# A change to a kernel

A Trainium2 kernel in raw Bass. Each change is traced through the code before it is run; then its result is given, and at the end why.

## The inputs

From the reference program:

~~~python
D_MODEL = 1024
BATCH = 1
SEQ = 512
DEPTH = 1
MEM_LEN = 256
N_MIXERS = 4
GROUP_WIDTH = D_MODEL // N_MIXERS
N_HEADS = 4
HEAD_DIM = GROUP_WIDTH // N_HEADS
GLA_KEY_DIM = HEAD_DIM // 2
GLA_LOWRANK = 16
GLA_GATE_NORM = 16.0
GDN_CONV = 4
CHUNK = 64
ROPE_BASE = 10000.0
XATTN_HEADS = 4
XATTN_HEAD_DIM = D_MODEL // XATTN_HEADS
D_FF = 2816
FFN_CONV = 3
EPS = 1e-6
IN_SPLITS = (
    GROUP_WIDTH, GROUP_WIDTH, GROUP_WIDTH, GROUP_WIDTH,
    GROUP_WIDTH, GROUP_WIDTH, GROUP_WIDTH, N_HEADS, N_HEADS, GROUP_WIDTH,
    N_HEADS * GLA_KEY_DIM, N_HEADS * GLA_KEY_DIM, GROUP_WIDTH, GLA_LOWRANK, GROUP_WIDTH,
    GROUP_WIDTH, GROUP_WIDTH, GROUP_WIDTH, GROUP_WIDTH,
)
IN_WIDTH = sum(IN_SPLITS)
DEPTH_2 = 2
RNN_WIDTH = 1024
RNN_BLOCKS = 16
RNN_CONV = 4
LRU_C = 8.0
NSA_HEADS = 16
NSA_KV_HEADS = 4
HEAD_DIM_2 = 64
GQA_REP = NSA_HEADS // NSA_KV_HEADS
CMP_BLOCK = 32
CMP_STRIDE = 16
CMP_HIDDEN = 128
SLC_BLOCK = 64
SLC_TOPK = 4
WINDOW = 256
Q_CHUNK = 64
SC_CONV = 3
def setup_inputs(seed=0):
    out = dict(first_inputs(seed))
    for name, value in second_inputs(seed + 1).items():
        if name != "x":
            out[name + "_2"] = value
    return out
def setup_inputs(seed=0):
    import zlib
    import numpy as np
    out = dict(_drawn_inputs(seed))
    spreads = {}
    factors = {'gdn_norm_w': 6.518,
     'gla_gk_bias': 8.0,
     'gla_norm_w': 6.05,
     'hgrn_norm_w': 5.979,
     'xattn_norm_w': 8.0,
     'mem_norm_w': 8.0,
     'norm_ffn_post_2': 3.081,
     'lru_b_r_2': 8.0,
     'lru_b_i_2': 7.516,
     'cmp_pe_k_2': 32.809,
     'cmp_pe_v_2': 8.0,
     'sc_conv_b_2': 6.023,
     'ffn_conv_b_2': 3.478,
     'ffn_norm_w': 8.0}
    for name, (base, spread) in spreads.items():
        noise = np.random.default_rng([zlib.crc32(name.encode()), seed]).standard_normal(out[name].shape)
        drawn = base * np.exp(spread * noise) if base else spread * noise
        out[name] = __import__('jax').numpy.asarray(drawn.astype(out[name].dtype))
    for name, factor in factors.items():
        out[name] = (out[name] * factor).astype(out[name].dtype)
    return out
~~~

## The kernel

This version passes the check below. Parts that the changes do not touch are left out, as marked.

~~~python
from contextlib import ExitStack
import numpy as np
import concourse.bass as bass
from concourse import mybir
ALU = mybir.AluOpType
ACT = mybir.ActivationFunctionType
F32 = mybir.dt.float32
F32R = mybir.dt.float32r
U32 = mybir.dt.uint32
I32 = mybir.dt.int32
AX_X = mybir.AxisListType.X
P = 128
T = 512
D = 1024
KT = D // P
# ... lines 16 to 30 left out
SLOT_KT = 8
BANKS = 8
PRODUCT_BANKS = 4
ACT_ROUNDS = (13, 26)
PRODUCTS = {
    "mix_in": (31, 8), "mix_out": (8, 8),
    "mem_k": (8, 8), "mem_v": (8, 8),
    "att_q": (8, 8), "att_o": (8, 8),
# ... lines 39 to 48 left out
def packed(tables):
    tables = {k: np.ascontiguousarray(v, dtype=np.float32) for k, v in tables.items()}
    at, where = 0, {}
    for k, v in tables.items():
        where[k] = (at, at + v.shape[1])
        at += v.shape[1]
    return np.concatenate(list(tables.values()), axis=1), where
def constants():
    part = np.arange(P)
    tok = np.arange(T)
    c = both = {}
# ... lines 60 to 100 left out
    return packed(both), packed(first), packed(second)
# ... lines 102 to 114 left out
    def __init__(self, engine, semaphore):
        self.engine, self.semaphore, self.count = engine, semaphore, 0
    def __call__(self, instruction):
        self.count += 1
        instruction.then_inc(self.semaphore, 1)
        self.engine.wait_ge(self.semaphore, self.count)
class Stage:
# ... lines 122 to 153 stand in the diff
        self.nc, self.ctx, self.dram = nc, ctx, dram
        self.place, self.aliases = {}, {}
        self.psum = ctx.enter_context(nc.psum_tensor("psum", [P, BANKS, T], F32))
        self.weights_landed = [ctx.enter_context(nc.semaphore(f"weights_landed{s}")) for s in range(RING)]
        self.weights_used = ctx.enter_context(nc.semaphore("weights_used"))
        self.weights_rounded = ctx.enter_context(nc.semaphore("weights_rounded"))
        self.weights_rounded_act = ctx.enter_context(nc.semaphore("weights_rounded_act"))
# ... lines 161 to 165 left out
        self.tiles, self.first_tile, self.by_act = [], {}, []
        for name, (n_out, kt) in PRODUCTS.items():
            self.first_tile[name] = len(self.tiles)
# ... lines 169 to 171 left out
        first = self.first_tile["ab_in"]
        self.by_act = list(range(first + ACT_ROUNDS[0], first + ACT_ROUNDS[1]))
# ... lines 174 to 176 left out
    def next_stages(self):
        self.before_last.close()
        self.before_last, self.previous = self.stage_sems, self.in_use
        self.stage_sems, self.in_use = self.ctx.enter_context(ExitStack()), []
    def clear_previous(self, pool, past=None):
        for semaphore in self.previous if past is None else past:
            pool.sem_clear(semaphore)
# ... lines 184 to 191 left out
    def rounded(self, ap):
        tensor = ap.tensor
        if tensor.name not in self.aliases:
            self.aliases[tensor.name] = self.nc.alloc_sbuf_tensor_at(
                f"rounded_{tensor.name}", list(tensor.shape), F32R, offset=self.place[tensor.name])
        return bass.AP(tensor=self.aliases[tensor.name], offset=ap.offset, ap=ap.ap)
    def const(self, name):
        for table, where in self.tables:
# ... lines 200 to 214 left out
    def load_ahead(self, sp, name):
        first = self.first_tile[name]
        self.load_weights(sp, first + RING, first + PRODUCTS[name][0] * self.chunks(name) + RING)
    def product_done(self, name, j):
        return self.first_tile[name] + (j + 1) * self.chunks(name)
    def split_weights(self, dve, name, j):
        self.split_until(dve, min(self.first_tile[name] + (j + 1) * self.chunks(name) + 2,
                   self.first_tile[{"mix_in": "mix_out", "ab_in": "ab_out"}[name]]
                   if name in ("mix_in", "ab_in") else len(self.tiles)))
# ... lines 224 to 229 left out
    def split_until(self, dve, last):
        nc = self.nc
        for i in range(self.next_split, last):
            n = self.tiles[i][3]
            raw, high = self.ring[:, i % RING, 0:n, :], self.high[:, i % HIGH, 0:n, :]
            dve.wait_ge(self.weights_landed[i % RING], 16 * (i // RING + 1))
            if i in self.by_act:
                dve.wait_ge(self.weights_rounded_act, self.by_act.index(i) + 1)
            else:
                if i >= HIGH:
                    dve.wait_ge(self.weights_used, i - HIGH + 1)
                nc.vector.tensor_copy(self.rounded(high), raw).then_inc(self.weights_rounded, 1)
                dve.wait_ge(self.weights_rounded, i + 1 - sum(t < i for t in self.by_act))
            nc.vector.tensor_tensor(self.rounded(raw), raw, self.rounded(high), ALU.subtract).then_inc(self.weights_split, 1)
        self.next_split = max(last, self.next_split)
    def product(self, pe, name, rhs, width, evacuated, between=None, inputs_ready=None, lead=1, banks_free=None,
                beside=None, upto=None):
        n_out, kt = PRODUCTS[name]
        n_out = n_out if upto is None else upto
        first, chunks = self.first_tile[name], self.chunks(name)
        for k in range(kt if lead > 1 else 0):
            if inputs_ready is not None:
                pe.wait_ge(inputs_ready, k + 1)
            for j in range(lead):
                if k == 0:
                    if banks_free is not None:
                        pe.wait_ge(banks_free[0], banks_free[1] - PRODUCT_BANKS + j + 1)
                    pe.wait_ge(self.weights_split, first + j + 1)
                last = self.passes(self.psum[:, j % PRODUCT_BANKS, 0:width], first + j, k, rhs(k), k == 0, k == kt - 1)
                if k == kt - 1:
                    last.then_inc(self.weights_used, 1)
            if beside is not None:
                beside(k)
        for j in range(lead if lead > 1 else 0, n_out):
            if j >= PRODUCT_BANKS:
                pe.wait_ge(evacuated, j - PRODUCT_BANKS + 1)
            elif banks_free is not None:
                pe.wait_ge(banks_free[0], banks_free[1] - PRODUCT_BANKS + j + 1)
            out = self.psum[:, j % PRODUCT_BANKS, 0:width]
            for c in range(chunks):
                i = first + j * chunks + c
                pe.wait_ge(self.weights_split, i + 1)
                n = self.tiles[i][3]
                for k in range(n):
                    kk = c * SLOT_KT + k
                    if j == 0 and inputs_ready is not None:
                        pe.wait_ge(inputs_ready, kk + 1)
                    last = self.passes(out, i, k, rhs(kk), kk == 0, kk == kt - 1)
                last.then_inc(self.weights_used, 1)
            if between is not None:
                between(j)
# ... lines 281 to 287 left out
    def normed(self, kk):
        return self.n[:, kk, :], self.n_low[:, kk, :]
# ... lines 290 to 292 left out
def add_squares(k, pool, squared, added, width=T, tiles=KT):
    nc = k.nc
    for j in range(tiles):
        pool.wait_ge(squared, j + 1)
        sq, total = k.squares[:, j % 2, 0:width], k.sum_sq[:, 0:width]
        if j == 0:
            nc.gpsimd.tensor_copy(total, sq).then_inc(added, 1)
        else:
            pool.wait_ge(added, j)
            nc.gpsimd.tensor_tensor(total, total, sq, ALU.add).then_inc(added, 1)
class Root:
    def __init__(self, k, name, width=T):
        self.k, self.width = k, width
        self.summed, self.root, self.done = (k.sem(f"{name}_{s}") for s in ("summed", "root", "rstd"))
        self.bank, self.rstd = k.psum[:, BANKS - 1, 0:width], k.rstd[:, 0:width]
    def tensor(self):
        self.k.nc.tensor.matmul(self.bank, self.k.const("ones"), self.k.sum_sq[:, 0:self.width],
                                start=True, stop=True).then_inc(self.summed, 1)
    def vector(self, dve):
        dve.wait_ge(self.root, 1)
        self.k.nc.vector.reciprocal(self.rstd, self.rstd).then_inc(self.done, 1)
        dve.wait_ge(self.done, 1)
    def scalar(self, act):
        act.wait_ge(self.summed, 1)
        self.k.nc.scalar.activation(self.rstd, self.bank, ACT.Sqrt, bias=self.k.const("eps"), scale=1.0 / D
                                    ).then_inc(self.root, 1)
def load_root_table(k):
    k.nc.scalar.activation(k.roots[:, 0, 0:1], k.const("eps"), ACT.Sqrt)
def edge(k, name, before, first_gain, gain=None, shift=None, then=None, y=None):
    nc = k.nc
    squared, added, out = (before.signals[s] for s in ("squared", "added", "out"))
    summed, rooted, inverted, spread, renewed, resquared, counted, scaled, shifted, steps, done = (
        k.sem(f"{name}_{s}") for s in ("summed", "rooted", "inverted", "spread", "renewed", "resquared", "counted",
                                       "scaled", "shifted", "steps", "done"))
# ... lines 327 to 335 left out
    def tensor(pe):
        pe.wait_ge(added, KT - 1)
        for c in range(TT):
            nc.tensor.matmul(k.psum[:, SUMS + c, 0:P], k.sum_sq[:, c * P:(c + 1) * P], ones, start=True, stop=False)
        pe.wait_ge(squared, KT)
        for c in range(TT):
            last = nc.tensor.matmul(k.psum[:, SUMS + c, 0:P], k.squares[:, (KT - 1) % 2, c * P:(c + 1) * P],
                                    ones, start=False, stop=True)
        last.then_inc(summed, 1)
        spread_root(pe, 0)
        if gain is None:
            return
        pe.wait_ge(out, KT - 2)
        keep_busy(k, pe, 11)
        for j in range(KT):
            pe.wait_ge(resquared, j + 1)
            for c in range(TT):
                last = nc.tensor.matmul(k.psum[:, SUMS + c, P:2 * P], k.squares[:, j % 2, c * P:(c + 1) * P], ones,
                                        start=(j == 0), stop=(j == KT - 1))
            last.then_inc(counted, 1)
            if j < KT - 1:
                keep_busy(k, pe, 1)
        spread_root(pe, 1)
        keep_busy(k, pe, 8)
    def root(act, i):
        nc.scalar.activation(k.roots[:, i, :].unsqueeze(2), k.psum[:, SUMS:SUMS + TT, i * P:i * P + 1], ACT.Sqrt,
                             bias=k.const("eps"), scale=1.0 / D).then_inc(rooted, 1)
    def scalar(act):
        act.wait_ge(summed, 1)
        root(act, 0)
        if gain is None:
# ... lines 367 to 373 left out
        root(act, 1)
# ... lines 375 to 383 left out
    def vector(dve):
        link = Link(dve, steps)
        if then is not None:
            k.split_weights(dve, then, 0)
        rstd = invert(dve, 0)
        dve.wait_ge(out, KT)
        for j in range(KT):
            dst = k.h if y is None else y
            step = nc.vector.scalar_tensor_tensor(dst[:, j, :], dst[:, j, :], first_gain[:, j:j + 1], rstd,
                                                  ALU.mult, ALU.mult)
            if y is not None:
# ... lines 395 to 397 left out
        if gain is None:
            return
        rstd = invert(dve, 1)
        for j in range(KT + 1):
# ... lines 402 to 404 left out
            if j >= 1:
                dve.wait_ge(shifted, j)
                low = k.n_low[:, j - 1, :]
                nc.vector.scalar_tensor_tensor(k.rounded(low), low, shift[:, j - 1:j],
                                               k.rounded(k.n[:, j - 1, :]), ALU.add, ALU.subtract
                                               ).then_inc(done, 1)
    return Stage(tensor=tensor, scalar=scalar, vector=vector, renewed=renewed, done=done)
def double_edge(k, name, before, first_gain, gain, shift, then):
    nc = k.nc
    squared, added, squared_scaled, added_scaled, out = (before.signals[s] for s in (
        "squared", "added", "squared_scaled", "added_scaled", "out"))
    summed, rooted, inverted, spread, renewed, scaled, shifted, steps, done = (
        k.sem(f"{name}_{s}") for s in ("summed", "rooted", "inverted", "spread", "renewed", "scaled", "shifted",
                                       "steps", "done"))
# ... lines 419 to 428 left out
    def tensor(pe):
        last = (KT - 1) % 2
        pe.wait_ge(added, KT - 1)
        for c in range(TT):
            nc.tensor.matmul(k.psum[:, SUMS + c, 0:P], k.sum_sq[:, c * P:(c + 1) * P], ones, start=True, stop=False)
        pe.wait_ge(squared, KT)
        for c in range(TT):
            end = nc.tensor.matmul(k.psum[:, SUMS + c, 0:P], k.squares[:, last, c * P:(c + 1) * P], ones,
                                   start=False, stop=True)
        end.then_inc(summed, 1)
        pe.wait_ge(added_scaled, KT - 1)
        pe.wait_ge(squared_scaled, KT)
        for c in range(TT):
            nc.tensor.matmul(k.psum[:, SCALED, c * P:(c + 1) * P], k.rstd[:, c * P:(c + 1) * P], ones, start=True, stop=False)
            end = nc.tensor.matmul(k.psum[:, SCALED, c * P:(c + 1) * P], k.scaled_squares[:, last, c * P:(c + 1) * P], ones,
                                   start=False, stop=True)
        end.then_inc(summed, 1)
        spread_root(pe, 0)
        keep_busy(k, pe, 3)
        spread_root(pe, 1)
        keep_busy(k, pe, 8)
# ... lines 450 to 460 left out
    def vector(dve):
# ... lines 462 to 466 left out
        k.split_weights(dve, then, 0)
# ... lines 468 to 484 left out
        for j in range(KT + 1):
# ... lines 486 to 490 left out
            if j >= 1:
                dve.wait_ge(shifted, j)
                low = k.n_low[:, j - 1, :]
                nc.vector.scalar_tensor_tensor(k.rounded(low), low, shift[:, j - 1:j],
                                               k.rounded(k.n[:, j - 1, :]), ALU.add, ALU.subtract
                                               ).then_inc(done, 1)
    return Stage(tensor=tensor, scalar=scalar, vector=vector, renewed=renewed, done=done)
# ... lines 498 to 500 left out
def memory_norm(k):
    nc = k.nc
    loaded, high, squared, added, done = (k.sem("mem_" + s) for s in ("loaded", "high", "squared", "added", "done"))
# ... lines 504 to 507 left out
    def scalar(act):
        act.wait_ge(loaded, 16)
        for j in range(KT):
            nc.scalar.activation(k.rounded(k.mem_high[:, j, :]), k.mem[:, j, :], ACT.Identity,
                                 scale=gain[:, j:j + 1]).then_inc(high, 1)
            if j >= 2:
                act.wait_ge(added, j - 1)
            nc.scalar.activation(squares[j % 2], k.mem[:, j, :], ACT.Square).then_inc(squared, 1)
    def pool(pool):
        for j in range(KT):
            pool.wait_ge(squared, j + 1)
            if j == 0:
                nc.gpsimd.tensor_copy(k.mem_sum, squares[0]).then_inc(added, 1)
            else:
                pool.wait_ge(added, j)
                nc.gpsimd.tensor_tensor(k.mem_sum, k.mem_sum, squares[j % 2], ALU.add).then_inc(added, 1)
    def low_part(dve, j):
        dve.wait_ge(high, j + 1)
        nc.vector.scalar_tensor_tensor(k.rounded(k.mem_low[:, j, :]), k.mem[:, j, :], gain[:, j:j + 1],
                                       k.rounded(k.mem_high[:, j, :]), ALU.mult, ALU.subtract).then_inc(done, 1)
    return Stage(sync=sync, scalar=scalar, pool=pool, added=added, done=done, low_part=low_part)
def memory_projections(k, norm, before):
# ... lines 530 to 534 left out
    def source(kk):
        return k.mem_high[:, kk, :], k.mem_low[:, kk, :]
    def sync(sp):
        k.load_ahead(sp, "mem_k")
        k.load_ahead(sp, "mem_v")
    def tensor(pe):
        pe.wait_ge(norm.signals["added"], KT)
        nc.tensor.matmul(bank[:, 0:MEM], k.const("ones"), k.mem_sum, start=True, stop=True).then_inc(summed, 1)
        pe.wait_ge(norm.signals["done"], KT)
        k.product(pe, "mem_k", source, MEM, k_out, banks_free=(before.signals["out"], KT))
        pe.wait_ge(before.signals["added"], KT)
        pe.wait_ge(rooted, 1)
        nc.tensor.matmul(bank, k.const("ones"), k.sum_sq[:], start=True, stop=True).then_inc(att_summed, 1)
        k.product(pe, "mem_v", source, MEM, v_out, banks_free=(k_out, KT))
    def scalar(act):
        act.wait_ge(summed, 1)
        nc.scalar.activation(k.mem_rstd, bank[:, 0:MEM], ACT.Sqrt, bias=k.const("eps"), scale=1.0 / D
                             ).then_inc(rooted, 1)
# ... lines 553 to 559 stand in the diff
        for name, dst, out in (("mem_k", k.mem_k, k_out), ("mem_v", k.mem_vt, v_out)):
            for j in range(KT):
                k.split_weights(dve, name, j)
                dve.wait_ge(k.weights_used, k.product_done(name, j))
                nc.vector.tensor_tensor(dst[:, j, :], k.psum[:, j % PRODUCT_BANKS, 0:MEM], k.mem_rstd, ALU.mult
                                        ).then_inc(out, 1)
                if name == "mem_v" and j == 1:
                    dve.wait_ge(att_rooted, 1)
                    nc.vector.reciprocal(k.rstd, k.rstd).then_inc(att_inverted, 1)
    return Stage(sync, tensor, scalar, vector, out=v_out, att_inverted=att_inverted)
def attention(k, memory, before):
# ... lines 571 to 574 left out
    scored, maxed, risen, normed, probs_turned, probs_kept, mixed, moved, done, steps = (
        k.sem("xa_" + s) for s in ("scored", "maxed", "risen", "normed", "turned", "kept", "mixed", "moved", "done",
# ... lines 577 to 581 left out
    def tensor(pe):
        def turn_values():
            pe.wait_ge(memory.signals["out"], KT)
            pe.wait_ge(memory.signals["att_inverted"], 1)
# ... lines 586 to 590 left out
        def scores(u):
# ... lines 592 to 597 left out
            for h in range(2):
                for kk in range(2):
                    f = 2 * (2 * hp + h) + kk
                    last = nc.tensor.matmul(k.psum[:, 4 + u % 2, h * MEM:(h + 1) * MEM],
                                            k.z[:, f, i * P:(i + 1) * P], k.mem_k[:, f, :],
                                            start=(kk == 0), stop=(kk == 1))
            last.then_inc(scored, 1)
        def turn_probs(u):
            pe.wait_ge(normed, 2 * (u + 1))
# ... lines 607 to 612 left out
        def values(f):
# ... lines 614 to 617 left out
            last.then_inc(mixed, 1)
# ... lines 619 to 629 left out
        pe.wait_ge(before.signals["done"], KT)
        k.product(pe, name, k.normed, T, out, between=between, banks_free=(memory.signals["out"], KT))
# ... lines 632 to 646 left out
    def scalar(act):
# ... lines 648 to 661 left out
        def move(f):
            act.wait_ge(mixed, f + 1)
# ... lines 664 to 687 left out
    def vector(dve):
# ... lines 689 to 695 left out
        def norm(u):
# ... lines 697 to 699 left out
            for h in range(2):
                p = k.scratch[:, u % 4, h * MEM:(h + 1) * MEM]
                nc.vector.tensor_scalar(p, p, s[:, h:h + 1], None, ALU.mult).then_inc(normed, 1)
        def parts(f):
            dve.wait_ge(moved, f + 1)
            split(k, link, k.att_high[:, f, :], k.att_low[:, f, :]).then_inc(done, 1)
        dve.wait_ge(memory.signals["att_inverted"], 1)
        for j in range(KT):
            k.split_weights(dve, name, j)
# ... lines 709 to 714 left out
            if j == 5:
                norm(0)
                largest(2)
                largest(3)
            if j == 6:
                norm(1)
                norm(2)
        norm(3)
        largest(4)
        largest(5)
        norm(4)
        largest(6)
        norm(5)
        parts(0)
        largest(7)
        norm(6)
        parts(1)
        norm(7)
        for f in range(2, KT):
            parts(f)
    return Stage(sync, tensor, scalar, vector, done=done, moved=moved)
class Modulation:
    def __init__(self, k, name, first, n, per, tiles, cond, after=None):
        self.k, self.first, self.n, self.per, self.tiles, self.cond, self.after = k, first, n, per, tiles, cond, after
# ... lines 739 to 745 left out
    def load_beside(self, sp, name):
        k = self.k
        first, chunks = k.first_tile[name] + RING, k.chunks(name)
        sp.wait_ge(k.weights_used, k.first_tile[name])
        if self.after is not None:
# ... lines 751 to 771 left out
    def finish(self, dve):
# ... lines 773 to 777 left out
        for part in range(a // KT, b // KT):
            norm = {1: "mix_pre", 2: "mix_post", 4: "ffn_pre", 5: "ffn_post"}.get(part % 6)
            if norm is not None:
                m = mod_part(k, part // 6, part % 6)
                link(nc.vector.scalar_tensor_tensor(m, m, 1.0, k.vec(f"{norm}_{part // 6}"), ALU.add, ALU.mult))
def mixer_projection(k):
    nc = k.nc
    name, n_out = "mix_in", PRODUCTS["mix_in"][0]
    consts_landed, vecs_landed, late_landed = (k.sem(s + "_landed") for s in ("consts", "vecs", "late"))
    x_landed = [k.sem(f"x_landed{j}") for j in range(KT)]
    x_squared, x_added, x_rooted, x_inverted, x_high, x_done = (
        k.sem("x_" + s) for s in ("squared", "added", "rooted", "inverted", "high", "done"))
# ... lines 790 to 801 left out
    up, x_ready, logs, negs, cum_done = (k.sem("dec_" + s) for s in ("up", "x", "logs", "negs", "cum"))
    reduced, tables, rotated, applied = (k.sem("rot_" + s) for s in ("reduced", "tables", "rotated", "applied"))
# ... lines 804 to 815 left out
    with nc.Block() as block:
        @block.sync
        def _(sp):
            first = k.first_tile[name]
# ... lines 820 to 825 left out
            sp.dma_start(k.tables[1][0][:], k.dram["consts_1"]).then_inc(late_landed, 16)
# ... lines 827 to 831 left out
        def _(pe):
# ... lines 833 to 855 left out
            def beside(kk):
                if kk + 3 < KT:
                    add_x_squares(kk + 3)
# ... lines 859 to 866 left out
            def gate_logits():
                pe.wait_ge(given, 32)
                nc.tensor.matmul(k.psum[:, 4, :], gla_up[64:96, :], k.z[64:96, MISC, :],
                                 start=True, stop=True).then_inc(up, 1)
# ... lines 871 to 921 left out
            k.product(pe, name, k.normed, T, out, between=behind, inputs_ready=x_done, lead=2, beside=beside)
        @block.scalar
        def _(act):
            link = Link(act, asteps)
            def prepare_x():
                act.dma_start(k.tables[0][0][:], k.dram["consts_0"]).then_inc(consts_landed, 16)
# ... lines 928 to 1001 left out
            def rotary_tables():
                act.wait_ge(reduced, 1)
                nc.scalar.activation(sin, ang, ACT.Sin).then_inc(tables, 1)
                link(nc.scalar.activation(cos, ang, ACT.Abs))
                nc.scalar.activation(cos, cos, ACT.Sin, bias=k.half_pi[:, 0:1], scale=-1.0).then_inc(tables, 1)
# ... lines 1007 to 1027 left out
        def _(dve):
# ... lines 1029 to 1071 left out
            def gate_bias():
                dve.wait_ge(up, 1)
# ... lines 1074 to 1132 left out
            def rotate(i):
                j = turn_tiles[i]
                dve.wait_ge(tables, 2)
# ... lines 1136 to 1146 left out
            k.split_until(dve, 1)
            low_part(0)
            k.split_until(dve, 2)
            for j in range(1, KT):
                low_part(j)
            k.split_until(dve, 4)
# ... lines 1153 to 1155 left out
            for j in range(n_out):
                k.split_weights(dve, name, j)
# ... lines 1158 to 1201 left out
def mixers(k):
    nc = k.nc
    filled, taken = k.sem("mx_filled"), k.sem("mx_taken")
    ret_scored, ret_weighted, ret_mixed, ret_kept = (
        k.sem("ret_" + s) for s in ("scored", "weighted", "mixed", "kept"))
# ... lines 1207 to 1220 left out
    past = k.previous
# ... lines 1222 to 1257 left out
    fwd, bwd, late = k.cross[0], k.cross[1], k.cross[2][:, 0:3 * P]
# ... lines 1259 to 1287 left out
    def last_norms(pe, kk):
        if kk == 1:
            for i in (6, 7):
                norm_spread(pe, i)
    def sync(sp):
        first = k.first_tile["mix_out"]
# ... lines 1294 to 1299 left out
    def tensor(pe):
# ... lines 1301 to 1460 left out
        def cross(u, s):
            cum, tq, tk, width, heads = units[u]
            pe.wait_ge(crossable, u + 1)
            q_late, k_early = late[:, 0:2 * P], late[:, 2 * P:3 * P]
# ... lines 1465 to 1794 left out
    def pool(pool):
# ... lines 1796 to 1825 left out
        k.clear_previous(pool, past)
    def vector(dve):
# ... lines 1828 to 1883 left out
        def decayed_pair(t):
# ... lines 1885 to 1890 left out
            both = bass.AP(tensor=keys.tensor, offset=keys.offset,
                           ap=[keys.ap[0], [step + b, 2], [2 * b, T // (2 * b)], [1, b]])
            nc.vector.tensor_tensor(qk[t % 2].rearrange("p (c o x) -> p o c x", o=2, x=b), both,
# ... lines 1894 to 1917 left out
        def cross_scale(u):
# ... lines 1919 to 1923 left out
            link(nc.vector.tensor_copy(late[:, 0:P], fwd[:, 2 * P:3 * P]))
            link(nc.vector.tensor_scalar(late[:, P:2 * P], fwd[:, 3 * P:T], k.mark[:, 3:4], None, ALU.mult))
            nc.vector.tensor_scalar(late[:, 2 * P:3 * P], bwd[:, 0:P], k.mark[:, 2:3], None, ALU.mult
# ... lines 1927 to 2040 left out
        k.split_until(dve, k.first_tile["mix_out"] + 1)
# ... lines 2042 to 2059 left out
        k.split_until(dve, k.first_tile["mix_out"] + 2)
# ... lines 2061 to 2077 left out
    return Stage(sync, tensor, scalar, vector, pool, finished=finished, last_norms=last_norms)
def residual_product(k, name, rhs, gain=None, mod=None, before=None, next_gain=None,
                     mixed=None, attended=None, memory=None):
    nc = k.nc
    out, squared, added, steps, done = (k.sem(f"{name}_{s}") for s in ("out", "squared", "added", "steps",
                                                                       "done"))
    high = k.sem(f"{name}_high")
    squared_scaled, added_scaled = (k.sem(f"{name}_{s}_scaled") for s in ("squared", "added"))
    def sync(sp):
        if mod is not None:
# ... lines 2088 to 2090 left out
    def tensor(pe):
        if mixed is not None:
            k.product(pe, name, rhs, T, out, inputs_ready=mixed.signals["finished"], lead=2,
                      beside=lambda kk: mixed.signals["last_norms"](pe, kk))
        elif attended is not None:
            k.product(pe, name, rhs, T, out, inputs_ready=attended.signals["done"], lead=2,
                      banks_free=(attended.signals["moved"], PRODUCT_BANKS))
        else:
            k.product(pe, name, rhs, T, out, inputs_ready=before.signals["hid_done"],
                      banks_free=(before.signals["out"], before.signals["n_out"]))
    def scalar(act):
        if mod is not None:
            mod.activate(act)
        if gain is None:
            load_root_table(k)
        for j in range(KT):
            act.wait_ge(out, j + 1)
            if gain is not None:
                nc.scalar.activation(k.rounded(k.n[:, j, :]), k.h[:, j, :], ACT.Identity,
                                     scale=gain[:, j:j + 1]).then_inc(high, 1)
            if j >= 2:
                act.wait_ge(added, j - 1)
            nc.scalar.activation(k.squares[:, j % 2, :], k.h[:, j, :], ACT.Square).then_inc(squared, 1)
            if next_gain is not None:
# ... lines 2115 to 2118 left out
    def pool(pool):
        if next_gain is None:
            add_squares(k, pool, squared, added)
            return
        for j in range(KT - 1):
            for squares, total, ready, done in ((k.squares, k.sum_sq[:], squared, added),
                                                (k.scaled_squares, k.rstd, squared_scaled, added_scaled)):
                pool.wait_ge(ready, j + 1)
                if j == 0:
                    nc.gpsimd.tensor_copy(total, squares[:, 0, :]).then_inc(done, 1)
                else:
                    pool.wait_ge(done, j)
                    nc.gpsimd.tensor_tensor(total, total, squares[:, j % 2, :], ALU.add).then_inc(done, 1)
    def vector(dve):
        link = Link(dve, steps)
        k.split_weights(dve, name, -1)
        for j in range(KT):
            k.split_weights(dve, name, j)
            if mod is not None:
                mod.sums(dve, j)
                if j == KT - 2:
                    mod.finish(dve)
# ... lines 2141 to 2146 stand in the diff
            if gain is not None:
                dve.wait_ge(out, j + 1)
                dve.wait_ge(high, j + 1)
                nc.vector.scalar_tensor_tensor(k.rounded(k.n_low[:, j, :]), k.h[:, j, :], gain[:, j:j + 1],
# ... lines 2151 to 2157 stand in the diff
    out, padded, tapped, gate_done, risen, hid_done, steps = (
        k.sem(f"{name}_{s}") for s in ("out", "padded", "tapped", "gate", "risen", "hid", "steps"))
    taps = k.vec(f"ffn_conv_{idx}")
    nt = 2 * FT if both else FT
    root = Root(k, name + "_root") if both else None
    up_in, hid_high, hid_low = k.up_in, k.hid_high, k.hid_low
    def sync(sp):
# ... lines 2165 to 2172 stand in the diff
        def rise(p):
            act.wait_ge(gate_done, p + 1)
            bias = k.vec(f"ffn_conv_b_{idx}")[:, p:p + 1] if not both else 0.0
# ... lines 2176 to 2181 stand in the diff
            if p >= 2:
                act.wait_ge(hid_done, p - 1)
            for s in range(2):
                j = 2 * p + s
                x = up_in[:, p % 2, s, 2:2 + T]
                if both:
                    act.wait_ge(out, j + 1)
# ... lines 2189 to 2192 left out
                if both or s == 0:
# ... lines 2194 to 2199 left out
    def vector(dve):
        link = Link(dve, steps)
        convs = 2 if both else 1
# ... lines 2203 to 2215 left out
        def hidden(p):
            dve.wait_ge(risen, p + 1)
            value = k.conv_v[:, p % 2, :] if both else up_in[:, p % 2, 1, 2:2 + T]
            link(nc.vector.tensor_tensor(hid_low[:, p, :], k.conv_g[:, p % 2, :], value, ALU.mult))
            split(k, link, hid_high[:, p, :], hid_low[:, p, :]).then_inc(hid_done, 1)
        def scaled(j):
            dve.wait_ge(k.weights_used, k.product_done(name, j))
            if j % 2 == 0 and j >= 4:
# ... lines 2224 to 2232 stand in the diff
            if both:
                scaled(2 * p)
            if p >= 1 and both:
                conv(p - 1, 1)
                hidden(p - 1)
            conv(p, 0)
            k.split_weights(dve, name, 2 * p + 1)
            if both:
# ... lines 2241 to 2243 left out
        if both:
            conv(FT - 1, 1)
        hidden(FT - 1)
    return Stage(sync, tensor, scalar, vector, out=out, n_out=2 * FT, hid_done=hid_done)
def plain_product(k, name, rhs, y, mod=None, before=None):
    nc = k.nc
    out, squared, added = (k.sem(f"{name}_{s}") for s in ("out", "squared", "added"))
    def sync(sp):
        if mod is not None:
# ... lines 2253 to 2255 left out
    def tensor(pe):
        if before is None:
            k.product(pe, name, rhs, T, out)
        else:
            k.product(pe, name, rhs, T, out, inputs_ready=before.signals["hid_done"],
                      banks_free=(before.signals["out"], before.signals["n_out"]))
    def scalar(act):
        if mod is not None:
            mod.activate(act)
        load_root_table(k)
        for j in range(KT):
            act.wait_ge(k.weights_used, k.product_done(name, j))
            if j >= 2:
                act.wait_ge(added, j - 1)
# ... lines 2270 to 2272 left out
    def pool(pool):
        add_squares(k, pool, squared, added, tiles=KT - 1)
    def vector(dve):
        for j in range(-1, KT):
            k.split_weights(dve, name, j)
            if mod is not None and j >= 0:
                mod.sums(dve, j)
        if mod is not None:
            mod.finish(dve)
    return Stage(sync, tensor, scalar, vector, pool, squared=squared, added=added, out=out)
# ... lines 2283 to 2286 left out
def ab_front(k, before):
# ... lines 2288 to 2292 left out
    gate_turned, gate_kept, spread, hid, pe_kept, acted, spread_hid, up, up_kept = (
        k.sem("af_" + s) for s in ("gate_turned", "gate_kept", "spread", "hid", "pe_kept", "acted", "spread_hid",
                                   "up", "up_kept"))
# ... lines 2296 to 2325 left out
    order = list(range(VS)) + [GR + i for i in range(4)] + [XR + i for i in range(KT)] + [GR + i for i in range(4, KT)]
# ... lines 2327 to 2333 left out
    def sync(sp):
# ... lines 2335 to 2344 left out
        sp.wait_ge(k.weights_used, k.first_tile[name])
        sp.dma_start(k.cmp_w2[:], k.dram["cmp_w2"]).then_inc(cmp_in, 16)
        sp.dma_start(cmp_w1, k.dram["cmp_w1"]).then_inc(cmp_in, 16)
        sp.dma_start(k.tables[1][0], k.dram["consts_2"]).then_inc(consts_in, 16)
        first = k.first_tile[name]
# ... lines 2350 to 2358 left out
    def tensor(pe):
# ... lines 2360 to 2377 left out
        def hidden_up():
# ... lines 2379 to 2387 left out
            last.then_inc(up, 1)
# ... lines 2389 to 2445 left out
        def values(t):
            i = k.first_tile[name] + n_tiles + t
# ... lines 2448 to 2450 left out
            for a in range(2):
                x_high, x_low = (k.rounded(part) for part in k.normed(2 * t + a))
# ... lines 2453 to 2463 left out
        k.product(pe, name, k.normed, T, out, between=between, inputs_ready=before.signals["done"],
                  lead=3, upto=n_tiles)
        for t in range(n_out - n_tiles):
            values(t)
    def scalar(act):
# ... lines 2469 to 2537 left out
        def root(i):
# ... lines 2539 to 2543 left out
        for j in range(n_out):
            if k.first_tile[name] + j + 2 in k.by_act:
                k.round_weights(act, k.first_tile[name] + j + 2)
# ... lines 2547 to 2579 left out
            if j == 30:
                for i in range(4):
                    root(i)
# ... lines 2583 to 2590 left out
            if j == 35:
                for i in range(4, 8):
                    root(i)
# ... lines 2594 to 2599 left out
    def vector(dve):
# ... lines 2601 to 2618 left out
        def keep_up():
            dve.wait_ge(up, 1)
# ... lines 2621 to 2708 left out
        k.split_weights(dve, name, -1)
# ... lines 2710 to 2715 left out
        for j in range(n_out):
            k.split_weights(dve, name, j)
# ... lines 2718 to 2768 left out
    return Stage(sync, tensor, scalar, vector, pool, recurrent=recurrent)
def sparse_attention(k, recurrent):
    nc = k.nc
    scored, biased, maxed, risen, normed, turned, kept, mixed, moved, steps = (
        k.sem("sa_" + s) for s in ("scored", "biased", "maxed", "risen", "normed", "turned", "kept",
                                   "mixed", "moved", "steps"))
# ... lines 2775 to 2786 left out
    with nc.Block() as block:
        @block.gpsimd
        def _(pool):
# ... lines 2790 to 2809 left out
            k.clear_previous(pool)
        @block.tensor
        def _(pe):
# ... lines 2813 to 2824 left out
            def transposes(m):
# ... lines 2826 to 2828 left out
                for s in range(2):
                    pe.wait_ge(normed, 2 * m + s + 1)
# ... lines 2831 to 2834 left out
            def values(m):
# ... lines 2836 to 2855 left out
                last.then_inc(mixed, 1)
# ... lines 2857 to 2866 left out
        def _(dve):
            link = Link(dve, steps)
            def norm(m):
# ... lines 2870 to 2874 left out
                for s in range(2):
# ... lines 2876 to 2878 left out
                    nc.vector.tensor_scalar(e, e, k.stats[:, 1, row(m, s):row(m, s) + 1], gate,
                                            ALU.mult, ALU.mult).then_inc(normed, 1)
# ... lines 2881 to 2887 left out
            for m, (p, i, b) in enumerate(items):
# ... lines 2889 to 2902 left out
                if m >= 1:
                    norm(m - 1)
# ... lines 2905 to 2908 left out
            norm(len(items) - 1)
            divide(PAIRS - 1)
        @block.scalar
        def _(act):
            def keep(m):
# ... lines 2914 to 2916 left out
                if m >= PTS:
                    act.wait_ge(mixed, m - PTS + 1)
# ... lines 2919 to 2924 left out
            def move(p):
                act.wait_ge(mixed, 8 * (p + 1))
# ... lines 2927 to 2944 left out
def short_conv_mixer(k, mod, before):
    nc = k.nc
    out, padded, steps, done, hid_done = (k.sem("sc_" + s) for s in ("out", "padded", "steps", "done", "hid_done"))
# ... lines 2948 to 2950 left out
    def tensor(pe):
        k.product(pe, "sc_in", k.normed, T, out, inputs_ready=before.signals["done"], lead=2)
    def scalar(act):
        mod.activate(act)
        for j in range(3 * KT):
            act.wait_ge(k.weights_used, k.product_done("sc_in", j))
            if j >= 6:
                act.wait_ge(done, j // 3 - 1)
            nc.scalar.copy(k.scratch[:, j % 6, :], k.psum[:, j % PRODUCT_BANKS, :]).then_inc(out, 1)
    def vector(dve):
# ... lines 2961 to 2963 left out
        k.split_weights(dve, "sc_in", -1)
        for i in range(KT):
            c, v, g = (k.scratch[:, (3 * i + x) % 6, :] for x in range(3))
            k.split_weights(dve, "sc_in", 3 * i)
            k.split_weights(dve, "sc_in", 3 * i + 1)
            dve.wait_ge(out, 3 * i + 2)
            if i >= 1:
                dve.wait_ge(done, i)
# ... lines 2972 to 2978 left out
            k.split_weights(dve, "sc_in", 3 * i + 2)
            dve.wait_ge(out, 3 * i + 3)
            nc.vector.tensor_tensor(hid_low[:, i, :], dst, g, ALU.mult).then_inc(done, 1)
            dve.wait_ge(done, i + 1)
            split(k, link, hid_high[:, i, :], hid_low[:, i, :]).then_inc(hid_done, 1)
# ... lines 2984 to 2986 left out
    return Stage(sync, tensor, scalar, vector, out=out, n_out=3 * KT, hid_done=hid_done)
def store_output(k, before):
    def sync(sp):
        for j in range(KT):
            sp.wait_ge(before.signals["renewed"], j + 1)
            sp.dma_start(k.dram["out"][:, j, :], k.h[:, j, :]).then_inc(k.stored, 16)
        sp.wait_ge(k.stored, 16 * KT)
    return Stage(sync)
def build(nc, dram, wheres, vec_at):
    with ExitStack() as ctx:
        k = Kernel(nc, ctx, dram)
        k.vec_at = vec_at
        k.tables = [(k.sb("consts_0", [P, dram["consts_0"].shape[1]]), wheres[0])]
# ... lines 3000 to 3014 left out
        with ExitStack() as first:
            k.tables.append((k.sb("consts_1", [P, dram["consts_1"].shape[1]], ctx=first), wheres[1]))
            k.ratio_c = k.sb("ratio_c", [P, T], ctx=first)[:]
            with ExitStack() as a:
                k.z = k.sb("z1", [P, 31, T], ctx=a)
                upper = k.sb("upper", [P, 12, T], ctx=a)
                with ExitStack() as b:
# ... lines 3022 to 3054 left out
                    delta = mixers(k)
# ... lines 3056 to 3059 left out
                k.mem_k, k.mem_vt = memory_rows(k.z[:, 0:4, :]), memory_rows(k.z[:, 24:28, :])
                k.mem_v = k.z[:, 4:8, :].rearrange("p (m a) x -> p m (a x)", m=2)
                mix_rhs = lambda kk: (k.mix_high[MIX_ORDER[kk]], k.mix_low[MIX_ORDER[kk]])
                norm = memory_norm(k)
                mixed = residual_product(k, "mix_out", mix_rhs, k.vec("att_norm"), mixed=delta, memory=norm)
                memory = memory_projections(k, norm, mixed)
                k.att_high, k.probs_t = k.z[:, 16:24, :], upper[:, 0:8, :]
                k.z = k.att_low = k.z[:, 8:16, :]
                k.next_stages()
                past = k.previous
                attended = attention(k, memory, mixed)
                att_o = residual_product(k, "att_o", lambda kk: (k.att_high[:, kk, :], k.att_low[:, kk, :]),
                                         k.vec("ffn_norm"), attended=attended)
# ... lines 3073 to 3079 stand in the diff
        k.arena = k.sb("arena", [P, 50 * T])
        k.rest = k.sb("rest", [P, 476])
        hidden_buffers(k)
        k.tables.append((tail(k, 0, dram["consts_2"].shape[1]), wheres[2]))
        k.z = tiles_of(k, 0, 37)
        k.ab_low = tiles_of(k, 37, KT)
        k.cmp_v = k.rest[:, 0:256].rearrange("p (g d) -> p g d", g=NG)
        k.cmp_k = k.rest[:, 256:320].rearrange("p (g n) -> p g n", g=2)
        k.stats = k.rest[:, 320:332].rearrange("p (a x) -> p a x", a=2)
        at = dram["consts_2"].shape[1]
        k.block_bias = tail(k, at, 128).rearrange("p (i g j) -> p i g j", i=TT, g=NG)
        k.gate_tok = tail(k, at + 128, TT * 3 * NQ).rearrange("p (c x) -> p c x", c=TT)
        k.cmp_w2 = k.rest[:, 332:460].rearrange("p (a d) -> p a d", a=2)
# ... lines 3093 to 3104 stand in the diff
                       for i in range(TT)] for a in range(2)]
        k.pt = k.n
        k.rows = k.scratch
        k.next_stages()
        sparse_attention(k, front.signals["recurrent"])
        k.next_stages()
        mod = Modulation(k, "ab_out", 16, 24, 4, *modulation_room(k.z[:, KS:KS + 8, :]))
        mixed = plain_product(k, "ab_out", lambda kk: (
            (k.z[:, XR + kk, :], k.z[:, GR + kk, :]) if kk < KT
            else (k.z[:, NQT + kk - KT, :], k.ab_low[:, kk - KT, :])), k.n, mod)
        norm_1 = edge(k, "ffn_norm_1", mixed, mod_part(k, 0, 2), mod_part(k, 0, 4), mod_part(k, 0, 3), "up_1", k.n)
        up_1 = ffn_up(k, 1, norm_1)
# ... lines 3117 to 3121 left out
        short_out = plain_product(k, "sc_out", k.hidden, k.n, before=short)
        norm_3 = edge(k, "ffn_norm_2", short_out, mod_part(k, 1, 2), mod_part(k, 1, 4), mod_part(k, 1, 3), "up_2", k.n)
        up_2 = ffn_up(k, 2, norm_3)
# ... lines 3125 to 3127 left out
        together(k, Stage(pool=k.clear_previous), mixed, norm_1, up_1, down_1, norm_2, short, short_out, norm_3, up_2, down_2, norm_4,
# ... lines 3129 to 3137 left out
def hidden_buffers(k):
# ... lines 3139 to 3141 left out
    k.hidden = lambda kk: (k.hid_high[:, kk, :], k.hid_low[:, kk, :])
def tiled(w):
    kk, n = w.shape
    if n % P:
        w = np.concatenate([w, np.zeros((kk, P - n % P), w.dtype)], axis=1)
    return np.ascontiguousarray(w.reshape(kk // P, P, -1, P).transpose(2, 1, 0, 3))
# ... lines 3148 to 3150 left out
def laid_out(x, mem, positions, mix_norm_w, w_in, gdn_conv_w, gdn_a_log, gdn_dt_bias, gdn_norm_w,
             gla_gk_up, gla_gk_bias, gla_norm_w, hgrn_lb_logits, hgrn_norm_w, w_out, xattn_norm_w,
             mem_norm_w, xattn_wq, xattn_wk, xattn_wv, xattn_wo, ffn_norm_w, ffn_up, ffn_conv_w,
# ... lines 3154 to 3159 left out
    tables = constants()
    for i, (table, _) in enumerate(tables):
        a[f"consts_{i}"] = table
    wheres = [where for _, where in tables]
# ... lines 3164 to 3175 left out
    in_order = w_out[0].reshape(KT, P, D)[list(MIX_ORDER)].reshape(D, D)
    a["w_mix_out"], a["w_att_q"], a["w_att_o"] = tiled(in_order), tiled(xattn_wq[0]), tiled(xattn_wo[0])
    gate, val = tiled(ffn_up[0][:, :FF]), tiled(ffn_up[0][:, FF:])
    a["w_up_0"] = np.stack([gate, val], axis=1).reshape(2 * FT, P, KT, P)
    a["w_down_0"] = tiled(ffn_down[0])
    up = np.zeros((32, P), np.float32)
    up[0:16] = gla_gk_up[0]
    a["gla_up"] = up
# ... lines 3184 to 3253 left out
~~~

## The check

Each version is built for the chip and then run in the instruction-level simulator with its race detector on. The run must end, and the outputs must be finite and agree with the reference within bounds. A version can fail by a data race, a semaphore race, a deadlock, NaN or inf, wrong values, a read of memory that it has not written, or a refusal by the build. The simulator fills memory that was never written with NaN and refuses most reads of bytes that still belong to an earlier tile.

## Change 1, to the kernel above

~~~diff
--- before.py
+++ after.py
@@ -122,32 +122,41 @@
     def __init__(self, sync=None, tensor=None, scalar=None, vector=None, pool=None, **signals):
         self.sync, self.tensor, self.scalar, self.vector, self.pool = sync, tensor, scalar, vector, pool
         self.signals = signals
+        self.view = None
+    def enter(self, k):
+        if self.view is not None:
+            k.z, k.tables = self.view[0], list(self.view[1])
 def together(k, *stages):
     with k.nc.Block() as block:
         @block.sync
         def _(sp):
             for stage in stages:
                 if stage.sync is not None:
+                    stage.enter(k)
                     stage.sync(sp)
         @block.tensor
         def _(pe):
             for stage in stages:
                 if stage.tensor is not None:
+                    stage.enter(k)
                     stage.tensor(pe)
         @block.scalar
         def _(act):
             for stage in stages:
                 if stage.scalar is not None:
+                    stage.enter(k)
                     stage.scalar(act)
         @block.gpsimd
         def _(pool):
             for stage in stages:
                 if stage.pool is not None:
+                    stage.enter(k)
                     stage.pool(pool)
         @block.vector
         def _(dve):
             for stage in stages:
                 if stage.vector is not None:
+                    stage.enter(k)
                     stage.vector(dve)
 class Kernel:
     def __init__(self, nc, ctx, dram):
@@ -553,7 +562,7 @@
         act.wait_ge(att_summed, 1)
         nc.scalar.activation(k.rstd, bank, ACT.Sqrt, bias=k.const("eps"), scale=1.0 / D).then_inc(att_rooted, 1)
     def vector(dve):
-        k.split_weights(dve, "mem_k", -1)
+        k.split_until(dve, k.first_tile["mem_k"] + 4)
         dve.wait_ge(rooted, 1)
         nc.vector.reciprocal(k.mem_rstd, k.mem_rstd).then_inc(inverted, 1)
         dve.wait_ge(inverted, 1)
@@ -2141,6 +2150,8 @@
             dve.wait_ge(k.weights_used, k.product_done(name, j))
             nc.vector.tensor_tensor(k.h[:, j, :], k.h[:, j, :], k.psum[:, j % PRODUCT_BANKS, :], ALU.add
                                     ).then_inc(out, 1)
+            if mixed is not None and j == KT - 1:
+                k.split_until(dve, k.first_tile["mem_k"] + 3)
             if memory is not None and 1 <= j <= 4:
                 memory.signals["low_part"](dve, 2 * j - 2)
                 memory.signals["low_part"](dve, 2 * j - 1)
@@ -2151,7 +2162,7 @@
                                                k.rounded(k.n[:, j, :]), ALU.mult, ALU.subtract).then_inc(done, 1)
     return Stage(sync, tensor, scalar, vector, pool, squared=squared, added=added, out=out, done=done,
                  squared_scaled=squared_scaled, added_scaled=added_scaled)
-def ffn_up(k, idx, before=None):
+def ffn_up(k, idx, before=None, residual=None):
     nc = k.nc
     name = f"up_{idx}"
     both = idx == 0
@@ -2165,8 +2176,13 @@
         k.load_ahead(sp, name)
     def tensor(pe):
         if both:
-            root.tensor()
-            k.product(pe, name, k.normed, T, out)
+            pe.wait_ge(residual.signals["added"], 1)
+            def sum_rows(kk):
+                if kk == KT - 1:
+                    pe.wait_ge(residual.signals["added"], KT)
+                    root.tensor()
+            k.product(pe, name, k.normed, T, out, inputs_ready=residual.signals["done"], lead=2, beside=sum_rows,
+                      banks_free=(residual.signals["out"], KT))
         else:
             k.product(pe, name, k.normed, T, out, inputs_ready=before.signals["done"], lead=2)
     def scalar(act):
@@ -2176,6 +2192,7 @@
             nc.scalar.activation(k.conv_g[:, p % 2, :], k.conv_g[:, p % 2, :], ACT.Silu, bias=bias
                                  ).then_inc(risen, 1)
         if both:
+            act.wait_ge(residual.signals["added"], 1)
             root.scalar(act)
         act.wait_ge(padded, 1)
         for p in range(FT):
@@ -2224,9 +2241,13 @@
                 dve.wait_ge(hid_done, j // 2 - 1)
             nc.vector.tensor_tensor(up_in[:, (j // 2) % 2, j % 2, 2:2 + T],
                                     k.psum[:, j % PRODUCT_BANKS, :], k.rstd, ALU.mult).then_inc(out, 1)
+        if both:
+            dve.wait_ge(residual.signals["added"], 1)
         nc.vector.memset(up_in[:, :, :, 0:2], 0.0).then_inc(padded, 1)
         k.split_weights(dve, name, -1)
         if both:
+            k.split_weights(dve, name, 0)
+            k.split_weights(dve, name, 1)
             root.vector(dve)
         for p in range(FT):
             k.split_weights(dve, name, 2 * p)
@@ -3073,7 +3094,9 @@
                 def clear_past(pool):
                     pool.wait_ge(att_o.signals["squared"], 1)
                     k.clear_previous(pool, past)
-                together(k, delta, norm, mixed, memory, attended, Stage(pool=clear_past), att_o)
+                early = (delta, norm, mixed, memory, attended, Stage(pool=clear_past), att_o)
+                for stage in early:
+                    stage.view = k.z, tuple(k.tables)
         k.tables.pop()
         k.next_stages()
         k.roots = k.sb("roots", [P, 4, TT])
@@ -3093,12 +3116,19 @@
         k.vs_tok = k.z[:, KC:KC + 2, :].rearrange("p a (b x) -> p (a b) x", x=256)
         k.vw_tok = k.z[:, VC:VC + 2, :].rearrange("p a (b x) -> p (a b) x", x=256)
         k.cmp_pt = k.z[:, VS:VS + 4, :]
-        up = ffn_up(k, 0)
+        up = ffn_up(k, 0, residual=att_o)
         down = residual_product(k, "down_0", k.hidden, before=up, next_gain=k.vec("final_norm"),
                                 mod=Modulation(k, "down_0", 0, 16, 3, *modulation_room(k.n_low)))
         norm = double_edge(k, "ab_norm", down, k.vec("final_norm"), mod_part(k, 0, 1), mod_part(k, 0, 0), "ab_in")
         front = ab_front(k, norm)
-        together(k, Stage(pool=k.clear_previous), up, down, norm, front)
+        past_att = k.previous
+        def clear_att(pool):
+            pool.wait_ge(up.signals["hid_done"], 2)
+            k.clear_previous(pool, past_att)
+        late = (up, Stage(pool=clear_att), down, norm, front)
+        for stage in late:
+            stage.view = k.z, tuple(k.tables)
+        together(k, *early, *late)
         idle = k.high[:, :, :, :].rearrange("p a b x -> p (a b x)")
         per = TT * (TT + 1) // 2 * P
         k.sel_bias = [[idle[:, a * per + i * (i + 1) // 2 * P:a * per + (i + 1) * (i + 2) // 2 * P]
~~~

### Trace

1. Hunks in order.
- `Stage` gains `view` and `enter`, and `together` calls `enter` before each engine body. This touches `k.z` and `k.tables` at emission time.
- `memory_projections.vector`: `split_weights("mem_k", -1)` (to first+2) becomes `split_until(first+4)`. It touches the ring, the high slots and `weights_split`.
- `residual_product.vector`: for `mix_out` at j=7, a split up to mem_k+3.
- `ffn_up` takes `residual`. The up_0 product now has `lead=2`, `inputs_ready=done`, `banks_free=(out, 8)`, and `root.tensor()` in `beside` at kk=7 (bank 7, `sum_sq`).
- up_0 scalar and vector wait for `added` >= 1. The vector body splits two tiles further before `root.vector`.
- `build`: the early `together` is removed and views are recorded. Late stages are recorded, `clear_att` waits for `hid_done` >= 2, and one `together(*early, *late)` follows.

2. Emission under changed names. Early bodies are now emitted after `k.z` and `k.tables` are rebound and `k.stats`, `k.ab_low` and others are bound. For `k.z` and `k.tables`, the view taken after `k.z = k.att_low = ...` equals what the old `together` saw, with consts_1 still in the list. The late view is taken before the merged call and holds consts_2. After it, `k.tables` is an equal list and `k.z` is unchanged. Does an early body read another of these names? `k.stats` is the only doubtful one: the definition of `s` in attention's `norm` is left out. Printed early lines read `k.mem_*`, `k.att_high`, `k.scratch`, `k.n`, `k.h` and `k.rstd`, and no printed line rebinds those. No fault is shown.

3. Handles after their stacks close. `delta` was already emitted after stack `b` closed, and its pool clears semaphores of a stack that `next_stages` had closed. `rounded` uses the recorded `place`, so a closed tensor keeps its address.

4. Semaphore reuse. Groups: G1 projection; G2 mixers, norm, mixed, memory; G3 attended, att_o; G4 up, down, norm, front. The `next_stages()` before G4 closes G2's stack, so G4 may hold G2's hardware semaphores. `clear_past` clears them on Pool after att_o `squared` >= 1. Can a G4 increment or wait come before that clear?
- Pool order is `clear_past`, then att_o's `add_squares`, whose first instruction gives `added` = 1. So `added` >= 1 implies the clears were executed.
- PE: `pe.wait_ge(residual.signals["added"], 1)` comes first.
- ACT: the same wait stands before `root.scalar`. DVE: it stands before the memset that increments `padded`.
- SP: up's body is `load_ahead`, on persistent semaphores. down's Modulation load first waits `weights_used` >= first_tile["down_0"], after every up product. Pool follows in program order.
All five are ordered.

5. `clear_att` clears G3 after `hid_done` >= 2. Which late waits touch G3?
- PE: `added` 1, `done` 1..8, `added` 8, and `out` 5, 6 (lead) and 7, 8 (j=2, 3). `hidden(1)` needs `scaled(3)`, hence `weights_used` past product 3, which follows all of these in PE order.
- ACT: its only late wait precedes the `risen` increments that `hidden(1)` waits for. DVE's wait precedes `hidden(1)` itself.
- Increments: `squared` 8 is consumed by Pool, `added` 8 and `done` 8 by PE, `high` 8 by DVE, `out` 8 by PE.
The `hid_done` wait is on a G4 semaphore; if that one had been G2's, the same queue would have cleared it earlier. Sparse attention, which may reuse G3's semaphores, is another block. Could Pool deadlock here? up has no pool body and its chain to `hid_done` = 2 needs only `added` = 8, issued before `clear_att`. It closes.

6. Splits around mem_k. Let M = first_tile["mem_k"]. At mixed j=7, `split_weights(name, 7)` reached M+2. After `weights_used` >= M, the new call splits tile M+2, needing used >= M+3-HIGH. HIGH is left out, but ab_in has `lead=3`, which needs three split tiles before any is used, so HIGH >= 3 and the wait is met. In memory, tile M+3 needs used >= M+4-HIGH, at most M+1. Does product 0 of mem_k depend on later DVE work? It needs norm `added` and `done` 8 (low parts issued at mixed j=1..4), mixed `out` >= 5, and split M+1: all earlier. `summed` and `rooted` do not gate it. No cycle. Landing of these tiles depends on `load_ahead("mix_out")`, which reaches M+RING. Later `split_weights("mem_k", 0)` asks for M+3 and does nothing; `next_split` never falls back.

7. up_0 product, with U its first tile. att_o's `split_weights(..., 7)` reaches U+2, which is what `lead=2` needs. First trip k=0: `done` >= 1, then bank 0 with `out` >= 5 and bank 1 with `out` >= 6; att_o tiles 4 and 5 had those banks. Middle k=3: `done` >= 4 covers n[3] and n_low[3], since DVE waited `high` 4 first. Last k=7: `done` >= 8 and both tiles increment `weights_used`, then `beside(7)` waits `added` 8 and writes bank 7. j=2 and 3 wait `out` 7 and 8; j=4 waits up's own `out` 1.

8. DVE in up: split 0 reaches U+3, split 1 reaches U+4. With HIGH=3, tile U+3 needs used >= U+1, product 0, which completes in the lead loop without up's DVE work. Then `root.vector` waits `root` from ACT, from `summed` from PE. PE's j=2 needs U+3, already split. No cycle.

9. Bank 7, `sum_sq` and `rstd`. `added` 8 orders Pool's sum before the matmul. `add_squares` is called with all KT tiles, so the sum is complete. Attention's use of the banks and of `k.rstd` ends before its `done`, which att_o's product waits for; ACT's write of `k.rstd` follows `summed`.

10. Removed barrier and overlaid SBUF. The arena reuses the space of z1, upper and consts_1. Could the `up_in[..., 0:2]` memset hit att_high or att_low while PE still reads them for products 1..7? `added` >= 1 alone would permit that, and the layout in `hidden_buffers` is left out. But DVE reaches the memset only after att_o's loop, where j=7 executed `dve.wait_ge(k.weights_used, k.product_done(name, j))` for the last product. All PE reads are complete whatever the offset. This corrects the impression that `added` was the protecting wait; it protects the semaphores.

11. Other late writes over early space: `scaled(j)` and the hidden tiles follow up products, and PE completes matmuls in program order by the Trainium skill's TensorE page, so att_o's are finished. ACT's first write beyond `rstd` follows `padded` and up's `out`. Modulation loads and the consts_2 DMA wait for up_0 or the whole of down_0 to be used. Pool's next data writes follow `clear_att`.

12. Weighing. No printed line gives an unordered access, an early semaphore use or a cycle. The riskiest new accesses are the up_in memset over old tiles, closed by att_o's last `weights_used` wait, and reused G2 semaphores, closed by `added` >= 1. Residual doubt lies in names rebound for unseen early bodies. The forecast is a pass.

Verdict before the run: it passes the check (chance of passing: 82 in 100).

### Result

The version passed the check. It also gave the right result on a Trainium2 chip.

## Why change 1 passed

A near version failed with a semaphore race:

~~~text
SemaphoreRace: Pool (I-9395) clears semaphore 242:att_o_out from 8 to 0 and is not ordered after PE (I-5443)'s wait for it >= 8, which this update can make false again: on hardware the wait may pass before that, after it, or never.
~~~

From that version to this one:

~~~diff
--- before.py
+++ after.py
@@ -3124,5 +3124,5 @@
         past_att = k.previous
         def clear_att(pool):
-            pool.wait_ge(up.signals["hid_done"], 1)
+            pool.wait_ge(up.signals["hid_done"], 2)
             k.clear_previous(pool, past_att)
         late = (up, Stage(pool=clear_att), down, norm, front)
~~~

The easiest place to break is `clear_att`. With `together(k, *early, *late)` no block boundary separates att_o's semaphores from their clear, and the up_0 product now waits on them through `banks_free=(residual.signals["out"], KT)`. In `product`, `banks_free[1] - PRODUCT_BANKS + j + 1` gives waits of 5, 6, 7 and 8 for j = 0 to 3, so the last PE wait on `att_o_out` is made for j=3.

`pool.wait_ge(up.signals["hid_done"], 2)` puts the clear after it. `hidden(1)` runs in DVE's trip p=2, after `scaled(4)` and after `scaled(3)`, whose call in trip p=1 must stand in the left-out lines under the second `if both:`. `scaled(3)` waits for `k.product_done(name, 3)`, which PE reaches only after its wait for 8.

With 1 the clear follows `hidden(0)`, called in trip p=1 after `scaled(2)` but before `scaled(3)`. That proves products 0 to 2 only. The message names exactly this pair: Pool clears `att_o_out` from 8 to 0, not ordered after PE's wait for it >= 8. The deciding rule is the message's: a clear that can make a wait false again must be ordered after that wait. The counts come from the code. The chip result given is for the passing version; the near version on the chip is not run.

The trace in hindsight. The forecast was right. Step 5 decided it: it listed PE's waits "`out` 5, 6 (lead) and 7, 8 (j=2, 3)" and tied `hidden(1)` to `scaled(3)`. The near message confirms that the wait for 8 is the critical one. Step 12 ranked other accesses as riskiest and did not note how tight the threshold of 2 is. Steps resting on left-out lines include step 2 (attention's `s` and other names rebound before early emission), step 5 (the call of `scaled(3)` ahead of `hidden(1)`), step 7 (that up_0 follows att_o in the tile order), step 9 (attention's last uses of banks and `rstd`), and step 11 together with step 4's Modulation load (whether the sync bodies call `load_beside`). The pass shows that none of these doubts caused a failure in the checked run.

To carry over. When merging blocks makes a later stage wait on an earlier stage's semaphores, find the last such wait on each engine, and check that the signal gating their clear proves that trip was passed, counting the loop trips by hand.
